# A change to a kernel

A Trainium2 kernel in Tile. Each change is traced through the code before it is run; then its result is given, and at the end why.

## The inputs

From the reference program:

~~~python
D_MODEL = 1024
BATCH = 1
SEQ = 512
DEPTH = 1
DEC_BATCH = 1
DEC_SEQ = 64
PAST_LEN = 1024
CHUNK = 64
EPS = 1e-6
D_FF = 4096
SSD_HEADS = 16
SSD_HEAD_DIM = 64
SSD_WIDTH = SSD_HEADS * SSD_HEAD_DIM
SSD_GROUPS = 4
SSD_STATE = 128
SSD_CONV = 4
SSD_CONV_DIM = SSD_WIDTH + 2 * SSD_GROUPS * SSD_STATE
ATT_HEADS = 8
ATT_HEAD_DIM = 64
ATT_WIDTH = ATT_HEADS * ATT_HEAD_DIM
ATT_LEFT_CHUNKS = 8
ATT_PAST = ATT_LEFT_CHUNKS * CHUNK
REL_CLIP = 128
MLSTM_HEADS = 4
MLSTM_HEAD_DIM = 128
MLSTM_WIDTH = MLSTM_HEADS * MLSTM_HEAD_DIM
IN_SIZES = (SSD_WIDTH, SSD_CONV_DIM, SSD_HEADS,
            ATT_WIDTH, ATT_WIDTH, ATT_WIDTH,
            MLSTM_WIDTH, MLSTM_WIDTH, MLSTM_WIDTH, MLSTM_WIDTH, MLSTM_HEADS, MLSTM_HEADS,
            3 * D_MODEL)
IN_DIM = sum(IN_SIZES)
kernel_name = "hybrid_streaming_ssd_band_mlstm_step"
~~~

The reference program's inputs, by name, type and shape:

~~~text
x_prompt: float32 [1, 512, 1024]
x_sample: float32 [1, 64, 1024]
cache_attn_k: float32 [1, 1, 512, 8, 64]
cache_attn_v: float32 [1, 1, 512, 8, 64]
state_ssd: float32 [1, 1, 16, 64, 128]
state_ssd_conv: float32 [1, 1, 3, 2048]
state_mlstm_c: float32 [1, 1, 4, 128, 128]
state_mlstm_n: float32 [1, 1, 4, 128]
state_mlstm_m: float32 [1, 1, 4]
norm_ffn1: float32 [1, 1024]
w_ffn1_in: float32 [1, 1024, 8192]
w_ffn1_out: float32 [1, 4096, 1024]
norm_mix: float32 [1, 1024]
w_in: float32 [1, 1024, 9752]
ssd_conv_w: float32 [1, 4, 2048]
ssd_conv_b: float32 [1, 2048]
ssd_dt_bias: float32 [1, 16]
ssd_a_log: float32 [1, 16]
ssd_d: float32 [1, 16]
ssd_norm: float32 [1, 1024]
attn_rel_bias: float32 [1, 257, 8]
mlstm_gate_bias: float32 [1, 8]
mlstm_norm: float32 [1, 512]
w_proj_ssd: float32 [1, 1024, 1024]
w_proj_attn: float32 [1, 512, 1024]
w_proj_mlstm: float32 [1, 512, 1024]
w_out: float32 [1, 1024, 1024]
norm_ffn2: float32 [1, 1024]
w_ffn2_in: float32 [1, 1024, 8192]
w_ffn2_out: float32 [1, 4096, 1024]
final_norm: float32 [1024]
~~~

## The kernel

This version passes the check below. Parts that the changes do not touch are left out, as marked.

~~~python
from collections import deque
from contextlib import ExitStack, contextmanager, nullcontext
from functools import partial
import numpy as np
import concourse.bass as bass
import concourse.tile as tile
from concourse import mybir
from concourse.masks import make_identity
F32 = mybir.dt.float32
F32R = mybir.dt.float32r
AF = mybir.ActivationFunctionType
ALU = mybir.AluOpType
AX = mybir.AxisListType
T = 576
TP = 512
HALVES = ((0, 256), (256, 320))
CH = [(0, 128), (128, 128), (256, 128), (384, 128), (512, 64)]
NB = 51
NS = 123
FH = 288
NPLAIN = 4
BUFS = {"g": 9, "t": 5, "P": 4, "Q": 2, "bias": 2}
FBUFS = {"P": 5, "g": 5, "s": 3}
WBUFS = {"wr": 5, "wx": 4, "wy": 2, "ph": 6, "pl": 6}
PBUFS = {"s": 2, "x": 2, "v": 1}
NWARM = 14
AHEAD = 5
EVAC = 300
NGATES = {10: 0, 11: 4}
STAY = (8, 9, 10, 11)
ORDER = [(c[0], int(c[1])) for c in "a0 a1 m0 s0 a2 a3 s1 m1 s2 m2 s3 m3".split()]
TC = {"schedule_with_timeline_sim": True}
C_G1, C_GM, C_GS, C_G2, C_GF = 0, 8, 16, 24, 32
C_D = 40
C_CW = 48
C_CB = 112
C_ML = 128
C_GB = 132
C_AL = 183
C_M0 = 134
C_CS = 135
C_N = 203
O_Z, O_X, O_B, O_C, O_DT = 0, 1024, 2048, 2560, 3072
O_AQ, O_AK, O_AV = 3088, 3600, 4112
O_MQ, O_MK, O_MV, O_MO, O_MI, O_MF = 4624, 5136, 5648, 6160, 6672, 6676
O_GS, O_GA, O_GM = 6680, 7704, 8728
class Rows(list):
    def __getitem__(self, at):
        p, k, t = at
        return super().__getitem__(k)[p, t]
class Hybrid:
    def __init__(self, ctx, tc, I, O):
        self.tc, self.nc, self.I, self.O = tc, tc.nc, I, O
        self.op = None
        self.stay = {}
        self.plan = []
        self.splan = []
        self.ahead = {}
        self.pin = {}
        self.b_i = 0
        self.jobs, self.gap, self.side = deque(), 0, iter(())
        nc = self.nc
        self.const = ctx.enter_context(tc.tile_pool(name="const", bufs=1))
        self.dram = ctx.enter_context(tc.tile_pool(name="scr", bufs=1, space=bass.MemoryType.DRAM))
        c = self.const
        self.R1 = c.tile([128, 8, T], F32, name="R1")
        self.rs = c.tile([128, T], F32, name="rs")
        self.small = ctx.enter_context(tc.tile_pool(name="small", bufs=8, reuse_waits="tile"))
        self.wt = ctx.enter_context(tc.tile_pool(name="wt", bufs=1, reuse_waits="tile"))
        self.xs = self.dram.tile([128, 8, T], F32, name="xs")
        self.ys = [self.dram.tile([128, T], F32, name=f"ys{i}") for i in range(16)]
        self.gs = [self.dram.tile([128, T], F32, name=f"gs{i}") for i in range(24)]
        self.scr = self.dram.tile([24, T], F32, name="scr_rows")
    @contextmanager
    def pools(self, name, **which):
        with ExitStack() as s:
            for n, kw in which.items():
                kw = kw or {}
                setattr(self, n, s.enter_context(self.tc.tile_pool(name=name + n, bufs=1, reuse_waits="tile", **kw)))
            yield
    PS = dict(space=bass.MemoryType.PSUM)
    def operand_tiles(self, pool):
        TG, ops = {}, {}
        for group in ((self.T_X1,), (self.T_X4,), (self.T_X3, self.T_A11), (self.T_A22,), (self.T_A21, self.T_X2)):
            n = len(group)
            hl = [pool.tile([128, n, 4, FH], F32R, name=f"T{p}{n}{group[0]}") for p in "HL"]
            TG[group[0]] = hl
            for i, t in enumerate(group):
                ops[t] = [v[:, i, :, :] for v in hl]
        return TG, ops
    def pair_of(self, pool, shape, names):
        return [pool.tile(shape, F32R, name=n) for n in names]
    @contextmanager
    def ffn_phase(self, name):
        with self.wide(name), self.pools(name, tp=None, wp=None):
            self.mixer = False
            self.TG, self.T = self.operand_tiles(self.tp)
            self.hidden = ExitStack()
            self.hidden_tiles(name)
            yield
            self.hidden.close()
    @contextmanager
    def wide(self, name):
        with self.pools(name, acc=self.PS, psp=self.PS):
            self.pbufs = {"x": 2}
            self.banks, self.bank_i = 6, 0
            yield
    def hidden_tiles(self, name):
        self.hidden.close()
        self.hidden.enter_context(self.pools(name, yp=dict(side="right"), qp=dict(side="right")))
        self.sqp = self.qp, {"na": 1, "sq": 2}
        self.YH, self.YL = self.pair_of(self.yp, [128, 8, T], ("YH", "YL"))
    def t(self, tag, shape=(128, T)):
        pool = self.gp if tag == "g" else self.fp
        return pool.tile(list(shape), F32, name=tag, tag=tag, bufs=BUFS[tag])
    def P(self, shape=(128, T)):
        pool, bufs = (self.fp, BUFS["P"]) if self.mixer else (self.wp, FBUFS["P"])
        return pool.tile(list(shape), F32, name="P", tag="P", bufs=bufs)
    def Q(self, shape=(128, 5, 128)):
        return self.fp.tile(list(shape), F32, name="Q", tag="Q", bufs=BUFS["Q"])
    def unit(self, shape, tag, bufs):
        return self.fp.tile(list(shape), F32, name=tag, tag=tag, bufs=bufs)
    def b(self, step, r0):
        i = 2 + self.b_i % 2 * 3
        self.b_i += 1
        self.nc.scalar.dma_start(self.R1[:, i:i + 2, :], self.rows(r0, 128, step))
        return [self.R1[:, i + j, :] for j in range(3)]
    def bank(self):
        i = self.bank_i % self.banks
        self.bank_i += 1
        return self.acc.tile([128, 512], F32, name="acc", tag=f"acc{i}", bufs=1)
    def half_bank(self, i):
        return self.acc.tile([128, 512], F32, name="acc", tag=f"acc{i}", bufs=1)[:, :FH]
    def ps(self, tag):
        return self.psp.tile([128, 512], F32, name="ps_" + tag, tag=tag, bufs=self.pbufs[tag])
    def squares(self, tag):
        pool, bufs = self.sqp
        if pool is self.op:
            return self.op.tile([128, T], F32, name=bufs[tag], tag=bufs[tag], bufs=2)[:, :320]
        if pool is self.wp:
            o = self.ring("wr") if tag == "na" else pool.tile([128, T], F32, name="g", tag="g", bufs=FBUFS["g"])
            return o[:, :320]
        return pool.tile([128, 320], F32, name=tag, tag=tag, bufs=bufs[tag])
    def sm(self):
        return self.small.tile([128, 8], F32, name="sm", tag="sm")
    def setup(self):
        nc, c = self.nc, self.const
        self.cst = c.tile([128, C_N], F32, name="cst")
        self.ones = c.tile([128, 128], F32, name="ones")
        nc.gpsimd.memset(self.ones, 1.0)
        self.mhalf = c.tile([128, 1], F32, name="mhalf")
# ... lines 152 to 154 left out
        for _ in range(NWARM):
            nc.tensor.matmul(warm[:, :128], self.ones, self.ones, start=True, stop=True)
        self.ident = c.tile([128, 128], F32, name="ident")
        make_identity(nc, self.ident)
        self.mask = c.tile([128, 128], F32, name="mask")
        nc.gpsimd.affine_select(out=self.mask, in_=self.ones, compare_op=ALU.is_ge, fill=0.0,
                                base=0, pattern=[[1, 128]], channel_multiplier=-1)
        self.zero = c.tile([128, 3], F32, name="zero")
        nc.gpsimd.memset(self.zero, 0.0)
    def weights(self, desc):
        nc = self.nc
        if desc in self.ahead:
            return self.ahead.pop(desc)
        i = len(self.plan)
        self.plan.append(desc)
        out = []
        for c in range(0, 1024, 512):
            w = self.ring("wr")
            nc.sync.dma_start(w, self.I["wblk"][i][:, c:c + 512])
            out.append(self.parts(w))
        return out
    def ring(self, tag, dt=F32, shape=(128, 512)):
        pool = self.gp if tag == "wy" else self.wt
        return pool.tile(list(shape), dt, name=tag, tag=tag, bufs=WBUFS[tag])
    def parts(self, src):
        n = src.shape[1]
        return self.split(src, self.ring("ph", F32R)[:, :n], self.ring("pl", F32R)[:, :n])
    def col(self, name, n0):
        return (name, 0, 1024, n0, 128), [(0, 128, 8)]
    def matmuls(self, ps, h, parts, c0, step, nk, xh, xl, k0):
        nc = self.nc
        a, n = HALVES[h]
        for k in range(nk):
            o = k * step + c0
            hi, lo = parts[o // 512]
            wsl = slice(o % 512, o % 512 + 128)
            for i, (wt, xx) in enumerate(((hi, xh), (hi, xl), (lo, xh))):
                nc.tensor.matmul(ps[:, :n], wt[:, wsl], xx[:, k0 + k, a:a + n],
                                 start=(k == 0 and i == 0), stop=(k == nk - 1 and i == 2))
    def gemm(self, tiles, xh, xl, k0=0, half_major=False, order=(0, 1)):
# ... lines 195 to 207 left out
        for desc, outs in tiles:
            wt = self.weights(desc)
            for c0, evac in outs:
                for h in range(2):
# ... lines 212 to 214 left out
                    evac(h, ps[:, :n], slice(a, a + n))
    def split(self, src, hi, lo):
        self.nc.scalar.copy(hi, src)
        self.nc.vector.tensor_tensor(lo, src, hi.bitcast(F32), op=ALU.subtract)
        return hi, lo
    def sumsq(self, x, k, h, acc, first=None):
        nc = self.nc
        a, n = HALVES[h]
        if first is True or first is None and k == 0:
            nc.scalar.activation(acc[:, :n], x[:, k, a:a + n], AF.Square)
            return
        sq = self.squares("sq")
        nc.scalar.activation(sq[:, :n], x[:, k, a:a + n], AF.Square)
        nc.vector.tensor_tensor(acc[:, :n], acc[:, :n], sq[:, :n], op=ALU.add)
    def rsqrt(self, r, src, m, scale, eps=1e-6):
        nc = self.nc
        first = nc.vector.tensor_scalar(r[:, :m], src, scale, eps, op0=ALU.mult, op1=ALU.add)
        second = nc.gpsimd.tensor_tensor(r[:, :m], r[:, :m], self.mhalf.broadcast_to([128, m]), op=ALU.pow)
        return first.ins, second.ins
    def total(self, sqs, n, pt):
        for c in range((n + 127) // 128):
            L = min(128, n - c * 128)
            for i, sq in enumerate(sqs):
                last = self.nc.tensor.matmul(pt[:L, c:c + 1], sq[:, c * 128:c * 128 + L], self.ones[:, 0:1],
                                             start=(i == 0), stop=(i == len(sqs) - 1))
        return last.ins
    def spread(self, pt, n):
        nc = self.nc
        r = self.sm()
        m = n // 128
        first = self.rsqrt(r, pt[:, :m], m, 1.0 / 1024)
        if n % 128:
            nc.vector.tensor_scalar(r[:64, m:m + 1], pt[:64, m:m + 1], 1.0 / 1024, 1e-6, op0=ALU.mult, op1=ALU.add)
            nc.gpsimd.tensor_tensor(r[:64, m:m + 1], r[:64, m:m + 1], self.mhalf[:64], op=ALU.pow)
        ps = self.ps("x")
        for c in range((n + 127) // 128):
            L = min(128, n - c * 128)
            nc.tensor.matmul(ps[:, c * 128:c * 128 + L], r[:L, c:c + 1].broadcast_to([L, 128]), self.ident[:L, :L],
                             start=True, stop=True)
        return ps, first
    def scaled(self, x, g0, hi, lo, k, sl, tile=False):
        nc = self.nc
        g = self.cst[:, g0 + k:g0 + k + 1]
        x = x if tile else x[:, k, sl]
        nc.scalar.activation(hi[:, k, sl], x, AF.Copy, scale=g)
        nc.vector.scalar_tensor_tensor(lo[:, k, sl], x, g, hi[:, k, sl].bitcast(F32),
                                       op0=ALU.mult, op1=ALU.subtract)
    def norm(self, x, g0, hi, lo):
        nc = self.nc
        with self.tc.high_priority(offset=1500):
            for h, (a, n) in enumerate(HALVES):
                sl = slice(a, a + n)
                acc = self.squares("na")
                for k in range(8):
                    self.scaled(x, g0, hi, lo, k, sl)
                    self.sumsq(x, k, h, acc)
                pt = self.ps("x")
                self.total([acc], n, pt)
                nc.scalar.copy(self.rs[:, sl], self.spread(pt, n)[0][:, :n])
    def norm_first(self, x, g0, hi, lo, pin):
        nc, tc = self.nc, self.tc
        after = []
        for h, (a, n) in enumerate(HALVES):
            sl = slice(a, a + n)
            sq = self.s0.tile([128, 8, n], F32, name="sq0", tag=f"sq{h}")
            pt = self.ps("x")
            with ExitStack() as order:
                for i in after:
                    order.enter_context(tc.issue_after(i))
                for k in range(8):
                    self.scaled(x, g0, hi, lo, k, sl)
                    nc.gpsimd.tensor_tensor(sq[:, k, :], x[:, k, sl], x[:, k, sl], op=ALU.mult)
                    if k:
                        nc.vector.tensor_tensor(sq[:, 0, :], sq[:, 0, :], sq[:, k, :], op=ALU.add)
                with tc.high_priority(offset=1500):
                    last = self.total([sq[:, 0, :]], n, pt)
                    if h == 0:
                        self.pin[pin] = last
                    ps, after = self.spread(pt, n)
                    nc.scalar.copy(self.rs[:, sl], ps[:, :n])
    def norm_out(self, x, g0, out):
        nc = self.nc
        with self.tc.high_priority(offset=1500):
            for h in (1, 0):
                a, n = HALVES[h]
                sl = slice(a, a + n)
                acc = self.squares("na")
                pt = self.ps("x")
                for k in range(8):
                    if h == 0 and k == 7:
                        sq = self.squares("sq")
                        nc.scalar.activation(sq[:, :n], x[:, k, sl], AF.Square)
                        self.total([acc, sq], n, pt)
                    else:
                        self.sumsq(x, k, h, acc)
                    nc.scalar.activation(x[:, k, sl], x[:, k, sl], AF.Copy, scale=self.cst[:, g0 + k:g0 + k + 1])
                if h:
                    self.total([acc], n, pt)
                    ps, _ = self.spread(pt, n)
                    rb = self.rs[:, :320]
                    nc.scalar.copy(rb, ps[:, :n])
                else:
                    r = self.sm()
                    self.rsqrt(r, pt[:, :2], 2, 1.0 / 1024)
        tr = [self.bank() for _ in range(4)]
        for k in range(8):
            for c in range(2):
                nc.tensor.transpose(tr[2 * c + k // 4][:, (k % 4) * 128:(k % 4 + 1) * 128],
                                    x[:, k, c * 128:(c + 1) * 128], self.ident)
        for i in range(4):
            o = self.ring("wr")
            if i % 2:
                nc.vector.tensor_scalar(o, tr[i], r[:, i // 2:i // 2 + 1], None, op0=ALU.mult)
            else:
                nc.scalar.activation(o, tr[i], AF.Copy, scale=r[:, i // 2:i // 2 + 1])
            eng = nc.sync if i % 2 else nc.scalar
            eng.dma_start(out[0][i // 2 * 128:(i // 2 + 1) * 128, i % 2 * 512:(i % 2 + 1) * 512], o)
        a, n = HALVES[1]
        sl = slice(a, a + n)
        for k in range(8):
            eng = nc.gpsimd if k % 2 else nc.vector
            eng.tensor_tensor(x[:, k, sl], x[:, k, sl], rb, op=ALU.mult)
            if k % 4 == 3:
                nc.sync.dma_start(out[1].rearrange("(k p) t -> p k t", p=128)[:, k - 3:k + 1, :], x[:, k - 3:k + 1, sl])
    def operands(self, x, g0, kk):
        nc = self.nc
        put = lambda src, t: self.split(src, *(v[:, :, kk, :] for v in self.TG[t]))
        buf = lambda tag: self.op.tile([128, 2, FH], F32, name=tag, tag=tag, bufs=2)
        b1, b2 = buf("xk"), buf("xk")
        for xk, k in ((b1, kk), (b2, kk + 4)):
            nc.vector.scalar_tensor_tensor(xk.rearrange("p h t -> p (h t)"), x[:, k, :],
                                           self.cst[:, g0 + k:g0 + k + 1], self.rs, op0=ALU.mult, op1=ALU.mult)
        put(b1[:, 0:1, :], self.T_X4)
        put(b2[:, 1:2, :], self.T_X1)
        d1 = buf("xd")
        nc.vector.tensor_tensor(d1, b1, b2[:, 1:2, :].broadcast_to([128, 2, FH]), op=ALU.subtract)
        put(d1, self.T_X3)
        d2 = buf("xd")
        nc.vector.tensor_tensor(d2[:, 0, :], b1[:, 1, :], b1[:, 0, :], op=ALU.subtract)
        nc.vector.tensor_tensor(d2[:, 1, :], b2[:, 0, :], b1[:, 0, :], op=ALU.subtract)
        put(d2, self.T_A21)
        d3 = buf("xd")[:, 0:1, :]
        nc.vector.tensor_tensor(d3, b2[:, 1:2, :], b2[:, 0:1, :], op=ALU.subtract)
        put(d3, self.T_A22)
    T_X3, T_A11, T_A21, T_X2, T_A22, T_X4, T_X1 = range(7)
    def fetch_sums(self, desc):
        nc = self.nc
        i = len(self.splan)
        self.splan.append(desc)
        w = desc[4] * 128
        src = self.I["sblk"][i].rearrange("p (q c) -> p q c", q=4)[:, :, :w]
        x12 = self.ring("wx", shape=(128, 2, 512))[:, :, :w]
        nc.sync.dma_start(x12, src[:, 0:2, :])
        return {"x12": x12, "src": src}, lambda: nc.gpsimd.dma_start(x12, src[:, 1:3, :], accum_op=ALU.add)
    def fetch(self, raw):
        for q in (2, 3, 0) if self.mixer else (0, 2, 3):
            raw[q] = self.ring("wr")[:, :raw["src"].shape[2]]
            self.nc.sync.dma_start(raw[q], raw["src"][:, q, :])
    def operand(self, raw, t):
        x12 = raw["x12"]
        add = lambda o, one, two: self.nc.gpsimd.tensor_tensor(o, one, two, op=ALU.add)
        if not self.mixer:
            if t in (self.T_X3, self.T_X4):
                add(x12[:, 0, :], x12[:, 0, :], raw[2 if t == self.T_X3 else 3])
            x3 = x4 = x12[:, 0, :]
        else:
            if t in (self.T_X3, self.T_X4) and "x3" not in raw:
                raw["x3"], raw["x4"] = self.ring("wy"), self.ring("wy")
                add(raw["x3"], x12[:, 0, :], raw[2])
                add(raw["x4"], raw["x3"], raw[3])
            x3, x4 = raw.get("x3"), raw.get("x4")
        return self.parts({self.T_X1: x12[:, 0, :], self.T_X2: x12[:, 1, :], self.T_X3: x3, self.T_X4: x4,
                           self.T_A11: raw[0], self.T_A22: raw[2], self.T_A21: raw[3]}[t])
    def stream(self, seq, order, banks):
        uses = [(n - d, t) for n in range(len(seq) + 1) for d, t in order if 0 <= n - d < len(seq)]
        raw, ops, st, begin = {}, {}, {}, {}
        def make(n, t):
            for m in range(n, min(n + 3, len(seq))):
                if m not in raw:
                    raw[m], begin[m] = self.fetch_sums(seq[m][0])
                if m in begin and (m < n + 2 or t == self.T_X3):
                    begin.pop(m)()
                if m < n + 2 and 0 not in raw[m]:
                    self.fetch(raw[m])
            ops[n, t] = self.operand(raw[n], t)
        for i, (n, t) in enumerate(uses):
            for u in uses[(i + AHEAD if i else 0):i + AHEAD + 1]:
                make(*u)
            _, moving, on = seq[n]
            o = st.setdefault(n, {})
            first = t in (self.T_X1, self.T_X4, self.T_A11)
            if first:
                o[t] = self.half_bank(banks(n)[t])
            ps = o[{self.T_X4: self.T_X4, self.T_A21: self.T_X4, self.T_A11: self.T_A11}.get(t, self.T_X1)]
            self.product(ps, ops.pop((n, t)), moving[t], first)
            with nullcontext() if self.mixer else self.tc.high_priority(offset=EVAC):
                on(t, ps)
            if t == self.T_X2:
                del raw[n], st[n]
    def pairs(self, seq):
        nc = self.nc
        order = ((0, self.T_X1), (0, self.T_A11), (1, self.T_A22), (0, self.T_X4), (0, self.T_X3), (1, self.T_X2),
                 (0, self.T_A21))
        H = (slice(0, FH), slice(FH, T))
        def tmp(ps, scale):
            o = self.gp.tile([128, FH], F32, name="uv", tag="uv", bufs=4)
            with self.tc.high_priority(offset=EVAC):
                nc.scalar.activation(o, ps, AF.Copy, scale=scale)
            return o
        def emit(ps, scale, other=None, op=None):
            def go(dst, a=0, b=FH, func=None):
                with self.tc.high_priority(offset=EVAC):
                    if other is None:
                        nc.scalar.activation(dst, ps[:, a:b], func or AF.Copy, scale=scale)
                        return
                    nc.vector.scalar_tensor_tensor(dst, ps[:, a:b], scale, other[:, a:b], op0=ALU.mult, op1=op)
                if func:
                    nc.scalar.activation(dst, dst, func)
            return go
        def pair(tiles, done):
            ((name, c1), s1, put1), ((_, c2), s2, put2) = tiles
            o = {}
            def on(t, ps):
                if t == self.T_X1:
                    o["v"] = tmp(ps, s1)
                elif t == self.T_X4:
                    o["m6"] = tmp(ps, s2)
                elif t == self.T_A11:
                    put1(1, H[1], emit(ps, s1, o["v"], ALU.add))
                elif t == self.T_X3:
                    o["u"] = tmp(ps, s2)
                elif t == self.T_A21:
                    put2(1, H[1], emit(ps, s2, o["u"], ALU.subtract))
                elif t == self.T_A22:
                    put2(0, H[0], emit(ps, -s2, o["m6"], ALU.add))
                else:
                    put1(0, H[0], emit(ps, s1))
                    if done:
                        done()
            return (name, 0, c1, c2, 4), self.T, on
        self.stream([pair(*p) for p in seq], order, lambda n: {self.T_X1: n % 2, self.T_X4: 2, self.T_A11: 2})
    def tick(self):
        next(self.side, None)
        if self.gap:
            self.gap -= 1
        while not self.gap and self.jobs:
            gap = next(self.jobs[0], None)
            if gap is None:
                self.jobs.popleft()
            else:
                self.gap = gap
    def drain(self):
        for _ in self.side:
            pass
        for job in self.jobs:
            for _ in job:
                pass
        self.jobs.clear()
    def plain(self, tiles, half_major=False):
        def evac(scale, put):
            def go(h, ps, sl):
                def emit(dst, a=0, b=None, func=None):
                    b = ps.shape[1] if b is None else b
                    self.nc.vector.scalar_tensor_tensor(dst, ps[:, a:b], scale, self.rs[:, sl.start + a:sl.start + b],
                                                        op0=ALU.mult, op1=ALU.mult)
                    if func:
                        self.nc.scalar.activation(dst, dst, func)
                put(h, sl, emit)
            return go
        self.gemm([((name, 0, 1024, c, 128), [(0, evac(scale, put))]) for (name, c), scale, put in tiles],
                  self.XH, self.XL, half_major=half_major)
    def product(self, ps, ops, moving, start):
        self.tick()
        hi, lo = ops
        th, tl = moving
        nk = hi.shape[1] // 128
        for kk in range(nk):
            wsl = slice(kk * 128, (kk + 1) * 128)
            for i, (wt, xx) in enumerate(((hi, th), (hi, tl), (lo, th))):
                self.nc.tensor.matmul(ps, wt[:, wsl], xx[:, kk, :], start=(start and kk == 0 and i == 0),
                                      stop=(kk == nk - 1 and i == 2), skip_group_check=True)
    def swiglu(self, done):
        nc = self.nc
        s = {}
        def on(t, ps):
            if t == self.T_X1:
                s["g"] = self.wp.tile([128, 2, FH], F32, name="g", tag="g", bufs=FBUFS["g"])
                nc.scalar.copy(s["g"][:, 1, :], ps)
            elif t == self.T_A11:
                nc.vector.tensor_tensor(s["g"][:, 1, :], ps, s["g"][:, 1, :], op=ALU.add)
            elif t in (self.T_X3, self.T_X4):
                s[t] = self.P((128, FH))
                nc.scalar.copy(s[t], ps)
            elif t == self.T_A22:
                a = s[self.T_X4]
                nc.vector.tensor_tensor(a, a, ps, op=ALU.subtract)
                nc.scalar.activation(a, a, AF.Silu)
            elif t == self.T_A21:
                a = s[self.T_X3]
                nc.vector.tensor_tensor(a, ps, a, op=ALU.subtract)
                nc.scalar.activation(a, a, AF.Silu)
                nc.gpsimd.tensor_tensor(s["g"][:, 1, :], s["g"][:, 1, :], a, op=ALU.mult)
            else:
                nc.vector.tensor_tensor(s["g"][:, 0, :], ps, s[self.T_X4], op=ALU.mult)
                done(s["g"])
        return on
    def residual(self, x, m, done):
        parts = {self.T_X1: (0, 1, 0.5), self.T_A11: (0, 1, 0.5), self.T_X3: (1, 1, -0.5), self.T_X4: (1, 0, 0.5),
                 self.T_A22: (1, 0, -0.5), self.T_A21: (1, 1, 0.5), self.T_X2: (0, 0, 0.5)}
        def on(t, ps):
            e, h, scale = parts[t]
            o = x[:, 2 * m + e, h * FH:(h + 1) * FH]
            self.nc.vector.scalar_tensor_tensor(o, ps, scale, o, op0=ALU.mult, op1=ALU.add)
            if t == self.T_X2 and done:
                done()
        return on
    def hidden_operands(self, kk, b1, b2):
        nc = self.nc
        put = lambda src, t: self.split(src, *(v[:, kk, :] for v in self.T2[t]))
        sub = lambda o, one, two: nc.vector.tensor_tensor(o, one, two, op=ALU.subtract)
        (b11, b12), (b21, b22) = ((b[:, 0, :], b[:, 1, :]) for b in (b1, b2))
        put(b22, self.T_X1)
        yield 1
        for t, b in ((self.T_A11, b12), (self.T_X3, b11)):
            d = self.P((128, FH))
            sub(d, b, b22)
            put(d, t)
            yield 1
        put(b11, self.T_X4)
        yield 1
        for t, one, two in ((self.T_A22, b22, b21), (self.T_A21, b12, b11), (self.T_X2, b21, b11)):
            sub(one, one, two)
            put(one, t)
            yield 1
    def rest(self, k, h):
        return [v[:, 3, :] for v in self.T2[(self.T_X1, self.T_A11, self.T_X4, self.T_A22)[2 * k + h]]]
    def hidden_parts(self, k, g):
        for h in range(2):
            self.split(g[:, h, :], *self.rest(k, h))
            yield 1
    def ffn(self, x, g0, win, wout, name, last=(0, 1)):
        nc = self.nc
        rs = self.rs
        def evac_a(box):
            def go(h, ps, sl):
                s = self.op.tile([128, 320], F32, name="s", tag="s", bufs=FBUFS["s"])
                n = ps.shape[1]
                nc.vector.tensor_tensor(s[:, :n], ps, rs[:, sl], op=ALU.mult)
                nc.scalar.activation(s[:, :n], s[:, :n], AF.Silu)
                nc.gpsimd.tensor_tensor(s[:, :n], s[:, :n], rs[:, sl], op=ALU.mult)
                box[h] = s
            return go
        def evac_b(box):
            def go(h, ps, sl):
                n = ps.shape[1]
                if h == 0:
                    box["g"] = self.wp.tile([128, 2, FH], F32, name="g", tag="g", bufs=FBUFS["g"])
                g = box["g"].rearrange("p h t -> p (h t)")
                nc.vector.tensor_tensor(g[:, sl], ps, box[h][:, :n], op=ALU.mult)
            return go
        def evac_o(ot):
            def go(h, ps, sl):
                nc.vector.scalar_tensor_tensor(x[:, ot, sl], ps, 0.5, x[:, ot, sl], op0=ALU.mult, op1=ALU.add)
            return go
        def at(c, j):
            return (8 * c + (j if c == 3 and j > 5 else j % 2 * (3 if c == 3 else 4) + j // 2)) * 128
        boxes = [{} for _ in range(NPLAIN)]
        tiles = []
        for j, box in enumerate(boxes):
            tiles.append(((win, 0, 1024, at(0, j), 128), [(0, evac_a(box))]))
            tiles.append(((win, 0, 1024, 4096 + at(0, j), 128), [(0, evac_b(box))]))
        with self.pools(name, op=None):
            self.gemm(tiles[:3], self.YH, self.YL, half_major=True)
# ... lines 588 to 591 left out
        def second_tiles():
            self.hidden.close()
            self.hidden.enter_context(self.pools(name, yp=dict(side="right")))
            _, self.T2 = self.operand_tiles(self.yp)
        second_tiles()
        got, free = {}, [True]
        def flush():
            if not free[0]:
                return
            for c, j in sorted(got):
                if c == 3 and j > 5:
                    self.jobs.append(self.hidden_parts(j - 6, got.pop((c, j))))
                elif j % 2 == 0 and (c, j + 1) in got:
                    self.jobs.append(self.hidden_operands(j // 2, got.pop((c, j)), got.pop((c, j + 1))))
                    if j == 6:
                        free[0] = False
        def unit(c, j):
            def done(g):
                got[c, j] = g
                flush()
            return (win, 0, 4096 + at(c, j), at(c, j), 4), self.T, self.swiglu(done)
        def out(c, m):
            def done():
                free[0] = True
                flush()
            return ((wout, 1024 * c, 256 * m, 256 * m + 128, 3 if c == 3 else 4), self.T2,
                    self.residual(x, m, done if m == 3 else None))
        for j, box in enumerate(boxes):
            got[0, j] = box["g"]
        flush()
        seq = [unit(0, j) for j in range(NPLAIN, 8)]
        for c in range(1, 4):
            seq += [unit(c, j) for j in range(2)] + [out(c - 1, m) for m in range(4)] + [unit(c, j) for j in range(2, 8)]
        seq += [out(3, m) for m in range(4)]
        order = ((0, self.T_X1), (1, self.T_A22), (0, self.T_A11), (1, self.T_A21), (0, self.T_X3), (1, self.T_X2),
                 (0, self.T_X4))
        self.stream(seq, order, lambda n: {self.T_X1: n % 3, self.T_A11: 3, self.T_X4: 4 + n % 2})
        self.drain()
        wt = {}
        for n, halves in [(n, (0, 1)) for n in range(6)] + [(n, (h,)) for h in last for n in (6, 7)]:
            m = n // 4
            if m not in wt:
                wt[m] = self.weights((wout, 3840, 256, m * 512, 512))
            for h in halves:
                ps = self.bank()[:, :FH]
                for k, (hi, lo) in enumerate(wt[m]):
                    th, tl = self.rest(k, h)
                    wsl = slice(n % 4 * 128, n % 4 * 128 + 128)
                    for i, (w, t) in enumerate(((hi, th), (hi, tl), (lo, th))):
                        nc.tensor.matmul(ps, w[:, wsl], t, start=(k == 0 and i == 0), stop=(k == 1 and i == 2))
                evac_o(n)(h, ps, slice(h * FH, (h + 1) * FH))
        self.sqp = self.wp, None
    def gates(self, pre):
        nc, TM = self.nc, self.TM
        view = lambda i, w: self.R1[:, i, 0:5 * w].rearrange("p (c w) -> p c w", w=w)
        X, u, d, p, q = view(1, 24), view(2, 20), view(3, 20), view(4, 20), view(5, 20)
        nc.gpsimd.memset(X[64:128, 4, :], 0.0)
        ps = self.ps("x")
        for c, (a, n) in enumerate(CH):
            nc.tensor.transpose(ps[:n, c * 24:(c + 1) * 24], pre[0:24, a:a + n], self.ident[0:24, 0:24])
# ... lines 652 to 654 left out
        S = X[:, :, 0:20]
# ... lines 656 to 677 left out
        ps = self.ps("x")
# ... lines 679 to 685 left out
        ps, ps2 = self.ps("x"), self.ps("s")
# ... lines 687 to 694 left out
        ms = self.small.tile([128, 8], F32, name="ms", tag="ms", bufs=1)
# ... lines 696 to 711 left out
        mo = self.small.tile([128, 2], F32, name="mo", tag="mo", bufs=1)
# ... lines 713 to 718 left out
        ps = self.ps("x")
# ... lines 720 to 723 left out
    def rows(self, r0, n, step=0):
        return bass.AP(self.scr.tensor, self.scr.offset + r0 * T, [[0, n]] + [[step * T, 2]] * bool(step) + [[1, T]])
    def attn_gemm(self, i):
        nc = self.nc
        out, count = {}, {}
        def put(then):
            def go(h, sl, emit):
                if then not in out:
                    out[then] = self.t("g")
                emit(out[then][:, sl])
                count[then] = count.get(then, 0) + 1
                if count[then] == 2 and then != "q":
                    nc.sync.dma_start(self.O[then][i * 128:(i + 1) * 128, :], out[then])
            return go
        tiles = [(("w_in", O_AQ + i * 128), 0.125, put("q")),
                 (("w_in", O_AK + i * 128), 1.0, put("k")), (("w_in", O_AV + i * 128), 1.0, put("v"))]
        return tiles, out
    def tok_major(self, src, dst, c0=0, s0=512):
        nc = self.nc
        ps = self.ps("x")
        for c in range(4):
            nc.tensor.transpose(ps[:, c * 128:(c + 1) * 128], src[:, c * 128:(c + 1) * 128], self.ident)
        with self.tc.high_priority(offset=EVAC):
            nc.scalar.copy(dst[:, 0:4, c0:c0 + 128], ps.rearrange("p (c f) -> p c f", f=128))
        ps2 = self.ps("x")
        nc.tensor.transpose(ps2[0:64, 0:128], src[:, s0:s0 + 64], self.ident)
        with self.tc.high_priority(offset=EVAC):
            nc.vector.tensor_copy(dst[0:64, 4, c0:c0 + 128], ps2[0:64, 0:128])
    def attn(self, i, t):
        nc = self.nc
        q, kT, vT = t["q"], t["k"], t["v"]
        H = (slice(0, 64), slice(64, 128))
# ... lines 756 to 772 left out
        def scaled(P, nk, total):
            r = self.sm()
            nc.vector.reciprocal(r[:, 0:1], total)
            nc.scalar.activation(P[:, :nk], P[:, :nk], AF.Copy, scale=r[:, 0:1])
        def turned(P, nk):
            PT = self.Q()
            for k0 in range(0, nk, 512):
                pt = self.ps("x")
                n = min(512, nk - k0)
                L = min(n, 128)
# ... lines 783 to 824 left out
        for c in range(4):
            PT = [turned(P, 128 * (c + 1)) for P in Ps]
# ... lines 827 to 835 left out
        PT = turned(Ps[0], 576)
# ... lines 837 to 848 left out
        def put(key, func=None):
            def go(hf, sl, emit):
                if key not in out:
                    out[key] = self.t("g")
                emit(out[key][:, sl], func=func)
            return go
        tiles = [(("w_in", off + h * 128), sc, put(d, f))
                 for off, d, sc, f in ((O_MK, "k", 128 ** -0.5, None), (O_MV, "v", 1.0, None), (O_MQ, "q", 1.0, None),
                                       (O_MO, "o", 0.5, AF.Tanh))]
        return tiles, out
    def ml(self, h, t):
        nc = self.nc
        q, k, v, o = t["q"], t["k"], t["v"], t["o"]
        nmB, eiB, _ = self.b(4, 16 + h)
# ... lines 863 to 872 left out
        D = self.P()
# ... lines 874 to 895 left out
        C = None
        for c, (a, n) in enumerate(CH):
            if c == 4:
                C = C0
# ... lines 900 to 914 left out
            C = C2
# ... lines 916 to 978 left out
        def zed(j, col):
            return ("w_in", col), 1.0, lambda h, sl, emit: emit(self.R1[:, j, sl])
        tiles = [conv("B", 8 + g, O_B + g * 128), conv("C", 12 + g, O_C + g * 128),
                 conv("x0", 2 * g, O_X + g * 256), conv("x1", 2 * g + 1, O_X + g * 256 + 128),
                 zed(0, O_Z + g * 256), zed(1, O_Z + g * 256 + 128)]
        return tiles, out
    def ssd(self, g, t):
# ... lines 986 to 992 left out
        last = nc.scalar.activation(self.R1[:, 0, :], self.R1[:, 0, :], AF.Silu)
# ... lines 994 to 1000 left out
        ps = self.ps("s")
# ... lines 1002 to 1006 left out
        ps = self.ps("s")
# ... lines 1008 to 1013 left out
        for j in range(2):
# ... lines 1015 to 1078 left out
            D = self.cst[:, C_D + 2 * g + j:C_D + 2 * g + j + 1]
# ... lines 1080 to 1096 left out
            R = self.R1[:, j, :]
# ... lines 1098 to 1106 left out
    def ssd_norm(self):
        self.nc.sync.dma_start(self.O["co"], self.co)
        yield 2
        for (a, n), acc in zip(HALVES, self.ss):
            pt = self.ps("x")
            self.total([acc], n, pt)
            yield 1
            self.nc.scalar.copy(self.rs[:, a:a + n], self.spread(pt, n)[0][:, :n])
            yield 1
    def merge_gates(self, i):
        nc = self.nc
        def put(n):
            box = []
            def go(h, sl, emit):
                if not box:
                    box.append(self.t("g"))
                emit(box[0][:, sl], func=AF.Tanh)
                box.append(h)
                if n in STAY:
                    self.stay[n] = box[0]
                elif len(box) == 3:
                    nc.sync.dma_start(self.gs[n], box[0])
            return go
        return [(("w_in", O_GS + n * 128), 0.5, put(n)) for n in (2 * i, 2 * i + 1)]
    def merge(self):
        nc, tc = self.nc, self.tc
        def rows():
            return [Rows(self.mp.tile([128, T], F32R, name=f"Y{v}", tag=f"{v}{i}", bufs=1) for i in range(8)) for v in "HL"]
        ys = [self.mp.tile([128, T], F32, name="y", tag="y", bufs=4) for _ in range(4)]
        YH, YL = rows()
        merged = self.mp.tile([128, 8, T], F32, name="merged")
        ZH, ZL = [Rows(self.xp.tile([128, T], F32R, name=f"Z{v}{i}") for i in range(8)) for v in "HL"]
        def load(src, eng=nc.gpsimd):
            y = ys.pop() if ys else self.mp.tile([128, T], F32, name="y", tag="y", bufs=4)
            eng.dma_start(y, src)
            return y
        gates = deque((8 * b + n) for b in (1, 2, 0) for n in range(8))
        loaded = deque()
        def fill(n):
            while gates and len(loaded) < n:
                i = gates.popleft()
                if i in STAY:
                    y = self.stay[i]
                else:
                    y = self.t("g")
                    self.last = nc.gpsimd.dma_start(y, self.gs[i]).ins
                loaded.append((i, y))
        def put(n, branch):
            box = {}
            def go(h, ps, sl):
                if not box:
                    i, box["t"] = loaded.popleft()
                    assert i == 8 * branch + n
                    fill(5)
                t = box["t"][:, sl]
                o = merged[:, n, sl] if branch == 1 else t
                nc.vector.scalar_tensor_tensor(o, t, 1.0, ps, op0=ALU.add, op1=ALU.mult)
                if branch != 1:
                    nc.gpsimd.tensor_tensor(merged[:, n, sl], merged[:, n, sl], t, op=ALU.add)
            return go
        def heads(*which, eng=nc.gpsimd):
            for i in which:
                y = load(self.ys[i], eng)
                if i < 4:
                    self.split(y, YH[:, i, :], YL[:, i, :])
                else:
                    self.scaled(y, C_ML - 4, YH, YL, i, slice(0, T), tile=True)
        def half(branch, which):
            w = ("w_proj_attn", "w_proj_mlstm")[branch - 1]
            for m in which:
                self.gemm([((w, 0, 512, m * 256, 256), [(e * 128, put(2 * m + e, branch)) for e in range(2)])],
                          YH, YL, k0=4 * branch - 4)
        def ssd(which):
            for k in which:
                y = load(self.ys[8 + k])
                nc.vector.scalar_tensor_tensor(y, y, self.cst[:, C_GS + k:C_GS + k + 1], self.rs,
                                               op0=ALU.mult, op1=ALU.mult)
                self.split(y, ZH[:, k, :], ZL[:, k, :])
        with tc.high_priority(offset=1500):
# ... lines 1186 to 1196 left out
        tiles = [(("w_proj_ssd", 0, 1024, n * 128, 128), [(0, put(n, 0))]) for n in range(8)]
# ... lines 1198 to 1203 left out
        XH, XL = rows()
# ... lines 1205 to 1208 left out
        def res(n):
            def go(h, ps, sl):
                nc.vector.scalar_tensor_tensor(self.R1[:, n, sl], ps, 0.5, self.R1[:, n, sl], op0=ALU.mult, op1=ALU.add)
            return go
        tiles = [(("w_out", 0, 1024, n * 128, 128), [(0, res(n))]) for n in range(8)]
# ... lines 1214 to 1216 left out
    def run(self):
# ... lines 1218 to 1240 left out
        with self.pools("m", gp=dict(side="right")):
            with self.pools("m", tp=None):
                self.TG, self.T = self.operand_tiles(self.tp)
                self.co = self.gp.tile([128, 16, 6], F32, name="co")
                self.TM = self.gp.tile([128, 5, 128], F32, name="TM")
# ... lines 1246 to 1254 left out
    def branches(self, x):
# ... lines 1256 to 1269 left out
            def put_gate(h, sl, emit):
                emit(pre[:, sl])
                nc.vector.tensor_scalar(pre[:, sl], pre[:, sl], self.cst[:, C_GB:C_GB + 1], None, op0=ALU.add)
            self.plain([(("gate", 0), 1.0, put_gate)])
        with self.pools("m", acc=self.PS, psp=self.PS, fp=None):
            self.pbufs = PBUFS
            self.sqp = self.fp, {"sq": 2}
            na = self.fp.tile([128, T], F32, name="sumsq")
            self.ss = [na[:, a:a + n] for a, n in HALVES]
            def queue(n):
                self.jobs.append(units[ORDER[n][0]][1](ORDER[n][1], got[ORDER[n]][1]))
                if n == len(ORDER) - 1:
                    self.jobs.append(self.ssd_norm())
# ... lines 1283 to 1286 left out
            gates = iter((0, 1, 2, 3, 8, 9, 10, 11, 6, 7, 4, 5))
            for n in range(2, len(ORDER)):
                for u in ORDER[n:n + 2]:
                    if u not in got:
                        got[u] = units[u[0]][0](u[1])
                tiles = got[ORDER[n]][0]
                if len(tiles) % 2:
                    tiles = tiles + [got[ORDER[n + 1]][0].pop()]
                seq += [(tiles[j:j + 2], None) for j in range(0, len(tiles), 2)]
                seq[-1] = (seq[-1][0], partial(queue, n))
                seq += [(self.merge_gates(next(gates)), None) for _ in range(NGATES.get(n, 1))]
            self.pairs(seq)
            self.drain()
_INS = {"xT": (1024, T), "wblk": (NB, 128, 1024), "sblk": (NS, 128, 2048), "cst": (128, C_N), "bias": (128, 8, 256), "ckT": (512, 512),
        "cv": (512, 512), "s0": (128, 1024), "mc0": (4, 128, 129)}
_OUTS = {"y0": (256, 1024), "y1": (1024, T - 256), "k": (512, T), "v": (512, T), "s": (2, 128, 1024), "co": (128, 16, 6),
         "c": (2, 4, 128, 129), "m": (4, 2)}
def build(tc, I, O):
    with ExitStack() as ctx:
        k = Hybrid(ctx, tc, I, O)
        k.run()
    return k.plan, k.splan
def pack(plans, inp):
    plan, splan = plans
    a = {k: np.asarray(v) for k, v in inp.items()}
    f32 = np.float32
# ... lines 1313 to 1315 left out
                              "w_ffn2_in", "w_ffn2_out")}
    gate = np.zeros((1024, 128), f32)
    gate[:, 0:16] = w["w_in"][:, O_DT:O_DT + 16]
    gate[:, 16:20] = w["w_in"][:, O_MF:O_MF + 4]
    gate[:, 20:24] = w["w_in"][:, O_MI:O_MI + 4]
    w["gate"] = gate
    wb = np.empty((NB, 128, 1024), f32)
    for i, (n, r0, nr, c0, ncol) in enumerate(plan):
        blk = w[n][r0:r0 + nr, c0:c0 + ncol]
        wb[i] = blk.reshape(nr // 128, 128, ncol).transpose(1, 0, 2).reshape(128, 1024)
    out["wblk"] = wb
    sb = np.zeros((NS, 128, 4, 4, 128), f32)
    for i, (n, r0, c1, c2, nk) in enumerate(splan):
        r1 = r0 + nk * 128
        for q, (c, r) in enumerate(((c1, r0), (c1, r1), (c2, r1), (c2, r0))):
            sb[i, :, q, :nk] = w[n][r:r + nk * 128, c:c + 128].reshape(nk, 128, 128).transpose(1, 0, 2)
    out["sblk"] = sb.reshape(NS, 128, 2048)
    cst = np.zeros((128, C_N), f32)
    for c, n in ((C_G1, "norm_ffn1"), (C_GM, "norm_mix"), (C_GS, "ssd_norm"), (C_G2, "norm_ffn2")):
        cst[:, c:c + 8] = a[n][0].reshape(8, 128).T
    cst[:, C_GF:C_GF + 8] = a["final_norm"].reshape(8, 128).T
    cst[:, C_D:C_D + 8] = np.repeat(a["ssd_d"][0], 64).reshape(8, 128).T
    cst[:, C_CW:C_CW + 64] = a["ssd_conv_w"][0].reshape(4, 16, 128).transpose(2, 1, 0).reshape(128, 64)
    cst[:, C_CB:C_CB + 16] = a["ssd_conv_b"][0].reshape(16, 128).T
    cst[:, C_ML:C_ML + 4] = a["mlstm_norm"][0].reshape(4, 128).T
    cst[0:16, C_GB] = a["ssd_dt_bias"][0]
    cst[16:20, C_GB] = a["mlstm_gate_bias"][0, 4:]
    cst[20:24, C_GB] = a["mlstm_gate_bias"][0, :4]
    cst[:, C_AL:C_AL + 16] = a["ssd_a_log"][0]
    cst[0:4, C_M0] = a["state_mlstm_m"][0, 0]
    cst[:, C_CS:C_CS + 48] = a["state_ssd_conv"][0, 0].reshape(3, 16, 128).transpose(2, 1, 0).reshape(128, 48)
    out["cst"] = cst
    idx = np.minimum(np.arange(128)[:, None] - np.arange(256)[None, :] + 256, 256)
    tab = a["attn_rel_bias"][0]
    out["bias"] = np.ascontiguousarray(tab[idx.clip(0)].transpose(0, 2, 1))
    out["ckT"] = np.ascontiguousarray(a["cache_attn_k"][0, 0].reshape(512, 512).T)
    out["cv"] = np.ascontiguousarray(a["cache_attn_v"][0, 0].reshape(512, 512))
    out["s0"] = np.ascontiguousarray(a["state_ssd"][0, 0].reshape(1024, 128).T)
    out["mc0"] = np.ascontiguousarray(np.concatenate([a["state_mlstm_c"][0, 0], a["state_mlstm_n"][0, 0][:, :, None]], axis=2))
    return out
def unpack(r):
    y1, k, v = (np.ascontiguousarray(r[n].T) for n in ("y1", "k", "v"))
    y = np.concatenate([r["y0"], y1], axis=0)
    res = [y[:TP].reshape(1, TP, 1024), y[TP:].reshape(1, 64, 1024)]
    for i, sl in enumerate((slice(0, TP), slice(TP, T))):
        n = sl.stop - sl.start
        res += [k[sl].reshape(1, 1, n, 8, 64), v[sl].reshape(1, 1, n, 8, 64),
                r["s"][i].T.reshape(1, 1, 16, 64, 128),
                r["co"][:, :, 3 * i:3 * i + 3].transpose(2, 1, 0).reshape(1, 1, 3, 2048),
                r["c"][i, :, :, :128].reshape(1, 1, 4, 128, 128), r["c"][i, :, :, 128].reshape(1, 1, 4, 128),
                r["m"][:, i].reshape(1, 1, 4)]
    return tuple(np.ascontiguousarray(x) for x in res)
def kernel(**inputs):
    import concourse.bacc as bacc
    from concourse.bass_utils import run_bass_kernel_spmd
    nc = bacc.Bacc("TRN2", target_bir_lowering=False, num_devices=1, dynamic_dma_scratch_size=8192)
    I = {k: nc.dram_tensor("in_" + k, s, F32, kind="ExternalInput").ap() for k, s in _INS.items()}
    O = {k: nc.dram_tensor("out_" + k, s, F32, kind="ExternalOutput").ap() for k, s in _OUTS.items()}
    with tile.TileContext(nc, **TC) as tc:
        plan = build(tc, I, O)
    arrays = {"in_" + k: v for k, v in pack(plan, inputs).items()}
    r = run_bass_kernel_spmd(nc, [arrays], core_ids=[0]).results[0]
    return unpack({k: r["out_" + k] for k in _OUTS})
~~~

## The check

Each version is built for the chip and then run in the instruction-level simulator with its race detector on. The run must end, and the outputs must be finite and agree with the reference within bounds. A version can fail by a data race, a semaphore race, a deadlock, NaN or inf, wrong values, a read of memory that it has not written, or a refusal by the build. The simulator fills memory that was never written with NaN and refuses most reads of bytes that still belong to an earlier tile. Tile gives a tile its slot at its first write; tiles of one tag take their slots in the order in which the code first writes them, while other ready work may be reordered; a deadlock over slots is found when the kernel is built.

## Change 1, to the kernel above

~~~diff
--- before.py
+++ after.py
@@ -58,6 +58,7 @@
         self.ahead = {}
         self.pin = {}
         self.b_i = 0
+        self.then = None
         self.jobs, self.gap, self.side = deque(), 0, iter(())
         nc = self.nc
         self.const = ctx.enter_context(tc.tile_pool(name="const", bufs=1))
@@ -310,9 +311,7 @@
                     nc.scalar.activation(x[:, k, sl], x[:, k, sl], AF.Copy, scale=self.cst[:, g0 + k:g0 + k + 1])
                 if h:
                     self.total([acc], n, pt)
-                    ps, _ = self.spread(pt, n)
-                    rb = self.rs[:, :320]
-                    nc.scalar.copy(rb, ps[:, :n])
+                    rb = self.spread(pt, n)[0][:, :n]
                 else:
                     r = self.sm()
                     self.rsqrt(r, pt[:, :2], 2, 1.0 / 1024)
@@ -332,8 +331,7 @@
         a, n = HALVES[1]
         sl = slice(a, a + n)
         for k in range(8):
-            eng = nc.gpsimd if k % 2 else nc.vector
-            eng.tensor_tensor(x[:, k, sl], x[:, k, sl], rb, op=ALU.mult)
+            nc.vector.tensor_tensor(x[:, k, sl], x[:, k, sl], rb, op=ALU.mult)
             if k % 4 == 3:
                 nc.sync.dma_start(out[1].rearrange("(k p) t -> p k t", p=128)[:, k - 3:k + 1, :], x[:, k - 3:k + 1, sl])
     def operands(self, x, g0, kk):
@@ -411,6 +409,8 @@
                 on(t, ps)
             if t == self.T_X2:
                 del raw[n], st[n]
+            if self.then:
+                self.then = self.then()
     def pairs(self, seq):
         nc = self.nc
         order = ((0, self.T_X1), (0, self.T_A11), (1, self.T_A22), (0, self.T_X4), (0, self.T_X3), (1, self.T_X2),
@@ -602,6 +602,8 @@
                 if c == 3 and j > 5:
                     self.jobs.append(self.hidden_parts(j - 6, got.pop((c, j))))
                 elif j % 2 == 0 and (c, j + 1) in got:
+                    if c == 3:
+                        self.jobs.append(iter((2,)))
                     self.jobs.append(self.hidden_operands(j // 2, got.pop((c, j)), got.pop((c, j + 1))))
                     if j == 6:
                         free[0] = False
@@ -610,36 +612,42 @@
                 got[c, j] = g
                 flush()
             return (win, 0, 4096 + at(c, j), at(c, j), 4), self.T, self.swiglu(done)
-        def out(c, m):
+        def rest(m, n):
+            w = self.ring("wr")
+            if m % 2 == 0:
+                self.tail = len(self.plan)
+                self.plan.append((wout, 3840, 256, m * 256, 512))
+            nc.sync.dma_start(w, self.I["wblk"][self.tail][:, m % 2 * 512:m % 2 * 512 + 512])
+            hi, lo = self.parts(w)
+            banks = deque((n % 3, (n + 2) % 3, 3, 4 + n % 2))
+            for e, h in ((0, 0), (0, 1), (1, 0), (1, 1)) if m < 3 else [(e, h) for h in last for e in range(2)]:
+                ps = self.half_bank(banks.pop())
+                for k in range(2):
+                    th, tl = self.rest(k, h)
+                    wsl = slice(k * 256 + e * 128, k * 256 + e * 128 + 128)
+                    for i, (w, t) in enumerate(((hi, th), (hi, tl), (lo, th))):
+                        nc.tensor.matmul(ps, w[:, wsl], t, start=(k == 0 and i == 0), stop=(k == 1 and i == 2))
+                evac_o(2 * m + e)(h, ps, slice(h * FH, (h + 1) * FH))
+        def out(c, m, n=None):
             def done():
+                if c == 3:
+                    self.then = partial(rest, m, n)
+                    return
                 free[0] = True
                 flush()
             return ((wout, 1024 * c, 256 * m, 256 * m + 128, 3 if c == 3 else 4), self.T2,
-                    self.residual(x, m, done if m == 3 else None))
+                    self.residual(x, m, done if m == 3 or c == 3 else None))
         for j, box in enumerate(boxes):
             got[0, j] = box["g"]
         flush()
         seq = [unit(0, j) for j in range(NPLAIN, 8)]
         for c in range(1, 4):
             seq += [unit(c, j) for j in range(2)] + [out(c - 1, m) for m in range(4)] + [unit(c, j) for j in range(2, 8)]
-        seq += [out(3, m) for m in range(4)]
+        seq += [out(3, m, len(seq) + m) for m in range(4)]
         order = ((0, self.T_X1), (1, self.T_A22), (0, self.T_A11), (1, self.T_A21), (0, self.T_X3), (1, self.T_X2),
                  (0, self.T_X4))
         self.stream(seq, order, lambda n: {self.T_X1: n % 3, self.T_A11: 3, self.T_X4: 4 + n % 2})
         self.drain()
-        wt = {}
-        for n, halves in [(n, (0, 1)) for n in range(6)] + [(n, (h,)) for h in last for n in (6, 7)]:
-            m = n // 4
-            if m not in wt:
-                wt[m] = self.weights((wout, 3840, 256, m * 512, 512))
-            for h in halves:
-                ps = self.bank()[:, :FH]
-                for k, (hi, lo) in enumerate(wt[m]):
-                    th, tl = self.rest(k, h)
-                    wsl = slice(n % 4 * 128, n % 4 * 128 + 128)
-                    for i, (w, t) in enumerate(((hi, th), (hi, tl), (lo, th))):
-                        nc.tensor.matmul(ps, w[:, wsl], t, start=(k == 0 and i == 0), stop=(k == 1 and i == 2))
-                evac_o(n)(h, ps, slice(h * FH, (h + 1) * FH))
         self.sqp = self.wp, None
     def gates(self, pre):
         nc, TM = self.nc, self.TM
@@ -1322,6 +1330,9 @@
     wb = np.empty((NB, 128, 1024), f32)
     for i, (n, r0, nr, c0, ncol) in enumerate(plan):
         blk = w[n][r0:r0 + nr, c0:c0 + ncol]
+        if nr == 256:
+            wb[i] = blk.reshape(2, 128, 2, 256).transpose(1, 2, 0, 3).reshape(128, 1024)
+            continue
         wb[i] = blk.reshape(nr // 128, 128, ncol).transpose(1, 0, 2).reshape(128, 1024)
     out["wblk"] = wb
     sb = np.zeros((NS, 128, 4, 4, 128), f32)
~~~

### Trace

1. The hunks in order.
- `__init__`: adds `self.then = None`.
- `norm_out`, first hunk: `rb` becomes the PSUM tile of tag "x" returned by `spread`; the copy into `rs` goes.
- `norm_out`, second hunk: all eight multiplies by `rb` run on VectorE.
- `stream`: calls `self.then()` at the end of a use.
- `flush`: a job `iter((2,))` goes ahead of `hidden_operands` for c == 3.
- `ffn`: new `rest(m, n)` uses rings wr/ph/pl, `plan`, tags acc0..acc5, `T2[..][:, 3, :]` and `x`. `out` arms it, and the tail loop after `drain` goes.
- `pack`: new layout for `nr == 256`.

2. `norm_out`, tag "x", `pbufs = {"x": 2}`. The tiles are pt(h=1), ps(h=1) = `rb` and pt(h=0). The third needs the first's slot, whose readers are `rsqrt` and the `tensor_scalar` in `spread`; both finish without `rb`. For h=0 `spread` is not called, so no fourth tile exists. The transposes use `self.bank()`, the acc tags. `rb` covers columns 0..319, written by c = 0, 1, 2 with L = 128, 128, 64 on 128 partitions. The multiply has one PSUM input, and VectorE may read PSUM; the GpSimd branch, which could not, is removed. The VectorE neighbours, `tensor_scalar(o, tr[i], ...)`, read other banks.

3. Indices. seq holds 4 + 3·(2+4+6) = 40 entries before the last line, and `len(seq)` is read before the extension. So out(3, m) has n = 40..43, its true position.

4. When `rest` fires. Round r issues (r,X1), (r−1,A22), (r,A11), (r−1,A21), (r,X3), (r−1,X2), (r,X4). `done` fires at (n,X2) in round n+1 and `self.then()` runs at the end of that same use. `rest` returns None, which clears `then`. For n = 43, round 44 holds A22, A21, X2, so the last call also happens inside `stream`.

5. PSUM tags for rest(0,40). `pop()` takes from the right: 4+40%2 = 4, then 3, then 42%3 = 0, then 40%3 = 1. Are any of these open?
- acc4 held (40,X4)/(40,A21), evacuated earlier in round 41.
- acc3 held (41,A11), already evacuated.
- acc0 held n = 39's X1 group, ended in round 40.
- acc1 held n = 40's group, whose X2 evacuation was traced just before.

The open group of n = 41 lies on acc2, and (41,X4) will take acc5. For n = 41 the tags are 5, 3, 1, 2, with n = 42 open on acc0. For n = 43 they are 5, 3, 0, 1, with nothing open. Each group starts with `start=(k == 0 and i == 0)` in its own bank.

6. Are the rest operands traced before `rest(0,40)` reads them? `hidden_parts` for units (3,6) and (3,7), n = 38 and 39, writes `T2[X1, A11, X4, A22][:, 3, :]`. One `tick` runs per product; number the seven ticks of round r as r.1 to r.7. `iter((2,))` gives gap 2 and is popped two ticks later.
- Unit (3,0) is n = 28, (3,1) is 29, out(2,·) is 30..33, and (3,2..7) is 34..39.
- `free[0]` went False at pair (2,6) and returns at (33,X2), tick 34.6. That flush queues the pause and operands kk = 0. Pause 34.7; pieces 35.2..36.1.
- (3,3), n = 35, is done at 36.6. Pause 36.7; kk = 1 pieces 37.2..38.1.
- (3,5), n = 37, is done at 38.6. Pause 38.7; kk = 2 pieces X1 39.2, A11 39.3, X3 39.4, X4 39.5, A22 39.6, A21 39.7, X2 40.1.
- `hidden_parts(0)` is queued at 39.6 and runs at 40.2 and 40.3.
- `hidden_parts(1)` is queued at 40.6 and runs at 40.7 and 41.1.

`rest(0,40)` is traced at 41.6, after all four splits. For c == 3 no pair has j == 6, so `free[0]` stays True.

7. Does the pause make out(3,0) read kk = 2 too early? `tick` runs before the matmuls of its product. (40,X1) at 40.1 needs the piece from 39.2, (40,A11) at 40.3 needs 39.3, (40,X3) at 40.5 needs 39.4, (40,X4) at 40.7 needs 39.5. (40,A22), (40,A21) and (40,X2) in round 41 need 39.6, 39.7 and 40.1. With nk = 3 only kk 0..2 are read. On the other side, out(2,3) last reads kk = 0 and kk = 3 at 34.6, before 35.2 and 40.2.

8. Ring pressure on ph/pl, 6 slots each. At use i, `make` has prepared uses up to i+5. At the end of use i, five operand pairs wait unconsumed, and `rest` takes the sixth. Its slot is the one of six allocations back, the operand of use i, whose product precedes `rest` on TensorE. The next `make` (i+6) wants the slot of use i+1, or the `rest` tile's slot if that is released first; either way the holder's matmuls are traced before the product of i+6. Six live tiles in six slots form no cycle. In round 44 fewer operands wait.

9. Ring wr, 5 slots, three tiles per entry, fetched for m < n+2 at make time. raw[40] and raw[41] exist before round 41. At (40,X2) the makes have reached (42,A11)'s neighbourhood: uses i+1..i+5 are (41,X4), (42,X1), (41,A22), (42,A11), (41,A21). So raw[43] was fetched at make(42,X1), before `rest`. Does `rest`'s tile wait on a reader traced later?
- The order of first writes is 42:q0, q2, q3, 43:q0, q2, q3, then w.
- Readers still untraced at that point: 42:q2 (X3, A22), 42:q3 (X4, A21), and all of 43.
- 42:q0 was read by make(42,A11), and 41:q3 by make(41,A21).

Five tiles, 42:q2, 42:q3, 43:q0, 43:q2, 43:q3, have readers traced after `rest`. They fill all five slots, and `w` is written after them in tag order. So `w` needs one of them released.

10. Following that wait. 42:q2 is released after the X3 add and the split of make(42,A22). The ph tiles in write order are (41,X4), (42,X1), (41,A22), (42,A11), (41,A21), rest, (42,X3), (41,X2), (42,X4), (43,X1), (42,A22). The ph tile for (42,A22) comes after `rest`'s ph tile, which is written by `scalar.copy(hi, w)` and needs `w`. 42:q3 is read by the split for (42,A21), 43:q0 by (43,A11), 43:q2 by (43,A22), 43:q3 by (43,A21); all have ph tiles later than `rest`'s. Every one of the five releases needs a ph write behind `rest`'s, which needs `w`, which needs a release. The cycle is closed. Without `w` the same five tiles fit exactly, which agrees with `"wr": 5`.

11. Plan and layout. Two entries are appended per call (m = 0, 2), with columns 0 and 512, so NB holds. The new `pack` gives [p, c, k, j]; half m%2 selects c, and `k*256 + e*128` selects output column 256m + 128e, tile 2m+e. The place in the plan could shift against prefetches; `run` and part of `ffn` are left out.

12. Weighing. Banks, job timing, layout and `rb` close. The wr/ph cycle at `rest(0,40)` follows from write order within each tag and holds on every schedule. The build should report a slot deadlock.

Verdict before the run: it deadlocks (chance of passing: 10 in 100).

### Result

The version deadlocked.

~~~text
DeadlockException: Deadlock detected!
Tile wx_8039 (needed by I-8040, InstDMACopy from kernel.py::365) is waiting for a slot of tag 'wx' (without tag= or offset=, a tile's tag is its name) of pool 'wt' (bufs=4); all of that tag's slots are held by wx_6449, wx_6590, wx_6746, wx_8030.
Tile wr_6929 (needed by I-6930, InstDMACopy from kernel.py::620) is waiting for a slot of tag 'wr' (without tag= or offset=, a tile's tag is its name) of pool 'wt' (bufs=5); all of that tag's slots are held by wr_6742, wr_6744, wr_6866, wr_6868, wr_6870.
If the tiles on a line above must be live at the same time, raise bufs= for their tag or give some of them another tag.
  line 1385, in kernel: with tile.TileContext(nc, **TC) as tc:
~~~

## Trying a fix

Steps 9 and 10 found this: wr_6929, needed by I-6930 at line 620, is `w` in `rest`; its five holders are entry 42's and 43's last tiles. wx_8039 at line 365 is a wait downstream. `w` needs a slot outside "wr", whose readers all precede `rest`.

~~~diff
--- before.py
+++ after.py
@@ -614,5 +614,5 @@
             return (win, 0, 4096 + at(c, j), at(c, j), 4), self.T, self.swiglu(done)
         def rest(m, n):
-            w = self.ring("wr")
+            w = self.wp.tile([128, 512], F32, name="g", tag="g", bufs=FBUFS["g"])
             if m % 2 == 0:
                 self.tail = len(self.plan)
~~~

Tag "g" has five slots of 576 words. Its last earlier readers are traced at 41.1, before `rest` at 41.6, and no unit follows, so 512 words fit without more space. The "wr" order returns to five tiles in five slots, and step 8 covers ph and pl. Four loads, then the norm's squares, share "g" in order. Left-out prefetches could disturb the plan, and wrong values hidden by the deadlock remain possible. Chance of passing: 84 in 100.

The patched version passed the check.

The run confirms that moving `w` to tag "g" removes the deadlock; the patched version was not run on a chip. The patch cures the fault and keeps the change. It gives up some freedom: the four loads share five "g" slots with the swiglu tiles. "wx_8039 at line 365 is a wait downstream" is likely, not shown by the message. "Left-out prefetches could disturb the plan" was a guess at left-out lines, and the outputs passed.

## Why change 1 failed

The check's description gives half of the rule: tiles of one tag are first written in code order. The other half is that Tile releases a slot only after every access to the tile that holds it. In the passing kernel the tail's `self.ring("wr")` in `weights` came after `stream` and `drain`, with every reader of the stream's "wr" tiles already traced.

On a chip. The build stops while the instructions are being ordered, so no program exists and nothing reaches a chip.

The trace in hindsight. Steps 9 and 10 decided it, and both hold.

Step 2 took `pbufs = {"x": 2}` for `norm_out` from `wide`, though its call is in left-out lines. Step 11 left the plan position open on left-out lines; the patched version keeps the append in `rest` and its outputs passed, which settles that doubt for this order. The trace named no second fault, and the run showed none. The patched version keeps the bank choice of step 5, and the simulator accepts it there. The stalled "wx" tag was not foreseen.

To carry over. When a change takes a tile from a shared ring in the middle of a prefetching stream, count that tag's tiles whose readers are traced later. If they fill `bufs`, check whether at least one of them can be released without the new tile. There is a deadlock when every release waits on it, through data or, as here, through a write to another tag that comes behind a tile that depends on the new one.
